# A change to a kernel

A Trainium2 kernel in raw Bass. Each change is traced through the code before it is run; then its result is given, and at the end why.

## The inputs

From the reference program:

~~~python
D_MODEL = 1024
BATCH = 1
SEQ = 512
DEPTH = 2
N_A = DEPTH // 2
N_B = DEPTH - N_A
PLE_DIM = 256
N_HEADS = 16
HEAD_DIM = 64
ROPE_DIM = 32
QK_DIM = HEAD_DIM + ROPE_DIM
Q_LORA = 384
KV_LORA = 256
MIX_WIDTH = N_HEADS * HEAD_DIM
MLA_IN = Q_LORA + KV_LORA + ROPE_DIM + MIX_WIDTH
SB_IN = 2 * MIX_WIDTH
ROPE_THETA = 10000.0
Q_BLOCK = 128
EPS = 1e-6
N_A_LAYERS = DEPTH // 2
N_B_LAYERS = DEPTH - N_A_LAYERS
CHUNK = 128
A_EXPAND = 2
A_WIDTH = A_EXPAND * D_MODEL
A_GROUPS = 16
A_GROUP_DIM = A_WIDTH // A_GROUPS
N_Q_HEADS = D_MODEL // HEAD_DIM
N_KV_HEADS = max(1, N_Q_HEADS // 8)
Q_PER_KV = N_Q_HEADS // N_KV_HEADS
B_WIDTH = N_Q_HEADS * HEAD_DIM
KV_WIDTH = N_KV_HEADS * HEAD_DIM
WINDOW = 128
EPS_2 = 1e-5
_drawn_inputs = setup_inputs
def setup_inputs(seed=0):
    out = dict(first_inputs(seed))
    for name, value in second_inputs(seed + 1).items():
        if name != "x":
            out[name + "_2"] = value
    return out
def setup_inputs(seed=0):
    import zlib
    import numpy as np
    out = dict(_drawn_inputs(seed))
    spreads = {}
    factors = {'mla_ln_g': 8.0,
     'mla_q_norm_g': 8.0,
     'mla_kv_norm_g': 8.0,
     'mla_q_head_g': 8.0,
     'mla_k_head_g': 8.0,
     'kv_ln_g': 8.0,
     'sb_ln_g': 8.0,
     'a_norm_g_2': 8.0,
     'a_ln_g_2': 31.36,
     'a_ln_b_2': 28.855,
     'a_bs_2': 8.0,
     'kv_norm_g_2': 23.258,
     'b_kv_2': 19.404,
     'b_norm_g_2': 21.512,
     'b_bq_2': 8.0,
     'b_sinks_2': 182.264,
     'final_norm_g_2': 20.359}
    for name, (base, spread) in spreads.items():
        noise = np.random.default_rng([zlib.crc32(name.encode()), seed]).standard_normal(out[name].shape)
        drawn = base * np.exp(spread * noise) if base else spread * noise
        out[name] = __import__('jax').numpy.asarray(drawn.astype(out[name].dtype))
    for name, factor in factors.items():
        out[name] = (out[name] * factor).astype(out[name].dtype)
    return out
~~~

## The kernel

This version passes the check below. Parts that the changes do not touch are left out, as marked.

~~~python
import numpy as np
from contextlib import ExitStack
import concourse.bass as bass
from concourse import mybir
F32 = mybir.dt.float32
F32R = mybir.dt.float32r
I32 = mybir.dt.int32
ALU = mybir.AluOpType
ACT = mybir.ActivationFunctionType
AX = mybir.AxisListType
P = 128
T = 512
# ... lines 13 to 15 left out
HEADS = 16
PAIRS = HEADS // 2
HD = 64
# ... lines 19 to 33 left out
def constants():
# ... lines 35 to 37 left out
    inv_swa = (np.float32(10000.0) ** (-np.arange(0, HD, 2, dtype=np.float32) / np.float32(HD))).astype(np.float32)
    ang = (np.arange(T, dtype=np.float32)[:, None] * inv_swa[None, :]).astype(np.float32)
    cos, sin = np.cos(ang), np.sin(ang)
    cos2 = np.concatenate([cos, cos], 1).reshape(MB, P, HD).transpose(1, 0, 2).reshape(P, MB * HD)
    sin2 = np.concatenate([-sin, sin], 1).reshape(MB, P, HD).transpose(1, 0, 2).reshape(P, MB * HD)
# ... lines 43 to 65 left out
class Chain:
# ... lines 67 to 78 left out
    def end(self, count):
        assert self.n - self.n0 == self.per, (self.n - self.n0, self.per)
        self.n, self.off = self.n0 + self.per * count, 0
# ... lines 82 to 85 left out
def build(nc, ctx, ins, out, cols):
    sems = {}
    def S(name):
        if name not in sems:
            sems[name] = ctx.enter_context(nc.semaphore(name))
        return sems[name]
# ... lines 92 to 107 left out
    SGM = at[0]
# ... lines 109 to 114 left out
    ident, keep_t, inv_mla = (cst[:, slice(*cols[n])] for n in ("ident", "keep_t", "inv_mla"))
# ... lines 116 to 130 left out
    def put(name, shape, kb, dt=F32, of=None):
        off = (R2 if of is None else of) + int(kb * 1024)
        assert of is not None or off + int(np.prod(shape[1:])) * 4 <= nc.sbuf_usable_end, name
        return nc.alloc_sbuf_tensor_at(name, shape, dt, offset=off)
# ... lines 135 to 139 left out
    p_tok = put("p_tok", [P, MB, PLE], 0, of=SGM)
# ... lines 141 to 143 left out
    q_tok = put("q_tok", [P, MB, HEADS * QK], 20)
    kv_tok = put("kv_tok", [P, MB, HEADS, 2 * HD], 44)
# ... lines 146 to 149 left out
    sq_tok = put("sq_tok", [P, MB, 4 * QK], 4, of=SGM)
    qT = [put(f"qT{s}", [P, T], 10 + 2 * s) for s in range(2)]
    kT = [put(f"kT{s}", [P, T], 14 + 2 * s) for s in range(2)]
    v_pair = put("v_pair", [P, MB, P], 18)
    q_ring = [put(f"q_ring{s}", [P, MB, QK], 76 + 1.5 * s) for s in range(2)]
    k_ring = [put(f"k_ring{s}", [P, MB, QK], 79 + 1.5 * s) for s in range(2)]
    rope = put("rope", [P, 5, MB, ROPE], 82)
    head_g = put("head_g", [P, 2, QK], 76)
    rope_b = [put(f"rope_b{s}", [P, MB, ROPE], 84.5 + 0.5 * s) for s in range(2)]
# ... lines 159 to 168 stand in the diff
    a_T = [put("a_T0", [P, TRI], 80), put("a_T1", [P, TRI], 4, of=SGM)]
    v_g = put("v_g", [P, GROUPS, MB, P], 0)
    ug = put("ug", [P, GROUPS, T], 32)
    wsT = put("wsT", [P, GROUPS, P], 64)
    ws_tok = put("ws_tok", [P, GROUPS, P], 72)
    bs_all = put("bs_all", [P, GROUPS, P], 72)
    v_ring = [put(f"v_ring{s}", [P, MB, P], 80 + 2 * s) for s in range(2)] + [put(f"v_ring{2 + s}", [P, MB, P], 2 * s, of=SGM) for s in range(2)]
    ln_g, ln_b = put("ln_g", [P, GW], 0, of=SG), put("ln_b", [P, GW], 8, of=SG)
# ... lines 177 to 179 left out
    k_dup = put("k_dup", [P, MB, 2, 2 * HD], 4)
# ... lines 181 to 187 left out
    bkv_all, bq_all = put("bkv_all", [P, KVW], 82), put("bq_all", [P, D], 0, of=SGM)
    cos2, sin2 = put("cos2", [P, MB, HD], 83), put("sin2", [P, MB, HD], 84)
    sink = put("sink", [P, HEADS], 85)
# ... lines 191 to 203 left out
    q_ss, k_ss = little(HEADS, MB), little(HEADS, MB)
# ... lines 205 to 210 left out
    minus_half = little(HEADS * MB)
# ... lines 212 to 239 left out
    LINEARS = [
        Linear("mla_cq", w_in, 8, columns(0, 672, 336), True, A0, items("h_mla")),
        Linear("mla_gate", w_in, 8, columns(672, 1696), False, A0, items("h_mla")),
        Linear("q_up", ins["mla_w_q_up"][0], 3, columns(0, HEADS * QK, 4 * QK), True, CQ[:3], IQ),
# ... lines 244 to 250 left out
        Linear("sb_q", w_sb, 8, columns(0, D), False, A1, items("h_sb")),
# ... lines 252 to 260 left out
        Linear("b_gate", w_b, 8, columns(D, 2 * D), False, A0, items("h_bq")),
# ... lines 262 to 267 left out
    group_read = []
    for L in LINEARS:
        lin[L.name] = L
        L.load0, L.group0 = len(loads), n_groups
        L.read, L.read0 = read_by.get(L.name, (L.name + "_read", 0))
        for g, (c0, w) in enumerate(L.groups):
            group_read.append((L.read, L.read0 + 4 * (g + 1)))
# ... lines 275 to 282 left out
    def end_load(name):
        return lin[name].load0 + lin[name].lpg * lin[name].n
# ... lines 285 to 287 left out
    def gain(name, k=0, rows=P):
        c = GAIN[name] + k
        return gains[0:rows, c:c + 1]
# ... lines 291 to 296 left out
    W_SCORES, W_PROBS, W_OUT, W_Q = (4, 6), 0, 2, 3
# ... lines 298 to 326 left out
    def _(pe):
# ... lines 328 to 331 left out
        def group(L, g, i=None, before={}):
            G = L.group0 + g
            for l, last in ((0, "o_read"), (1, "o2_read")):
                if G == lin[f"out{l}"].group0 + 1:
                    pe.wait_ge(S(last), HEADS)
# ... lines 337 to 339 left out
            if G == lin["b_out"].group0 + 1:
                pe.wait_ge(S("ow_read"), HEADS)
            if G == lin["g_g"].group0 + 1:
                pe.wait_ge(S("sv_read"), 4 + GROUPS)
            if G in norm_bank:
                pe.wait_ge(S("rstd_ok"), norm_bank[G])
            banks = ps[4 * (G % 2):4 * (G % 2) + 4]
            if G >= 2:
                pe.wait_ge(S(group_read[G - 2][0]), group_read[G - 2][1] + (0 if i is None else 8 * i))
# ... lines 349 to 356 left out
            for k in range(L.kt):
                r = L.load0 + g * L.lpg + k // 2
                if k % 2 == 0:
                    pe.wait_ge(S("lo_ready"), (r + 1) + (0 if i is None else 2 * L.lpg * i))
# ... lines 361 to 371 left out
                if k % 2 == 1 or k == L.kt - 1:
                    mm.then_inc(S("ring_used"), 1)
        def linear(name, r=None, before={}, late={}):
            L = lin[name]
            if name in LOOPED:
                with pe.Fori(0, L.n // 2) as i:
                    for g in range(2):
                        group(L, g, i)
            else:
                for g in range(L.n):
                    group(L, g, before=late if g == L.n - 1 else {} if g else before if r is None else norm(r, L.group0))
# ... lines 383 to 388 left out
        def norm(r, G):
            bank = ps[4 * ((G + 1) % 2) + 3]
            def sums():
                if r:
                    pe.wait_ge(S(group_read[G - 1][0]), group_read[G - 1][1])
# ... lines 394 to 414 left out
        def latents(first, last):
            def do():
                G = lin["q_up"].group0
                pe.wait_ge(S(group_read[G - 2][0]), group_read[G - 2][1])
                for k in range(first, last):
# ... lines 420 to 428 left out
        def to_T(s, ring, sem, bank=7):
# ... lines 430 to 439 left out
        def mla_scores(h, s, first):
# ... lines 441 to 443 left out
            for j in reversed(range(MB)):
                b, c = QRY_BANK[j]
                n = (j + 1) * P
                pe.matmul(ps[b][:, c:c + n], qT[s][0:QK, j * P:(j + 1) * P], kT[s][0:QK, 0:n],
                          start=j != 0, stop=False, skip_group_check=True)
                pe.matmul(ps[b][:, c + j * P:c + n], ident_r[:, :], causal_r[:, :], start=False, stop=True, skip_group_check=True)\
                    .then_inc(S("s_done"), 1)
        def mla_probs_T(h, first):
# ... lines 452 to 454 left out
            for n, q in enumerate(reversed(range(MB))):
# ... lines 456 to 461 left out
        def mla_values(h, pair, first):
            pe.wait_ge(S("pT_a"), h + 1)
            pe.wait_ge(S("pT_b"), h + 1)
            pe.wait_ge(S("v_ok"), pair + 1)
            if not first:
                pe.wait_ge(S("o_read"), h)
            for j in range(MB):
                t = pe.matmul(ps[6][:, j * P:T], v_pair[:, j, :], prT[:, KEY_COL[j]:KEY_COL[j] + T - j * P],
                              start=j == 0, stop=j == MB - 1, skip_group_check=True)
            t.then_inc(S("o_done"), 1)
        def mla_pair(i, first=False, last=False):
            a, b = 2 * i, 2 * i + 1
            mla_scores(a, 0, first)
            if first:
                pe.wait_ge(S(group_read[G + 3][0]), group_read[G + 3][1])
# ... lines 477 to 482 left out
            if not last:
                mla_q(a + 2, 0)
            mla_values(a, i, first)
            if not last:
                mla_k(a + 2, 0)
            mla_probs_T(b, False)
        G = lin["kv_up"].group0
        assert G % 2 == 0
        def first_head():
            pe.wait_ge(S(group_read[G + 2][0]), group_read[G + 2][1])
# ... lines 493 to 497 left out
        mla_pair(0, first=True)
        with pe.Fori(1, PAIRS - 1) as i:
            mla_pair(i)
        mla_pair(PAIRS - 1, last=True)
        def on_the_way(l):
# ... lines 503 to 509 left out
            def spatial_weights():
                pe.wait_ge(S("o2_read"), HEADS)
# ... lines 512 to 517 left out
            if l:
                return {2: extra_inputs, 6: spatial_weights}
            return {1: lambda: mla_values(HEADS - 1, PAIRS - 1, False), 2: extra_inputs}
        pe.wait_ge(S("pT_a"), HEADS)
        linear("out0", before=on_the_way(0))
        linear("proj0")
        linear("gate0")
# ... lines 525 to 540 stand in the diff
        def sb_tails(h, s):
            for j in reversed(range(MB)):
                b, c = KEY_BANK[j]
                if j in (0, MB - 1):
                    pe.wait_ge(S("sp_done"), 2 * h + (1 if j else 2))
                for k in range(j, MB):
                    n = T - k * P
                    to = ps[3 * s + b][:, c + (k - j) * P:c + (k - j) * P + n]
                    w = neg_tri_r if k == j else neg_one_r
                    pe.matmul(to, w[:, :], sp_h[:, KEY_COL[k]:KEY_COL[k] + n], start=False, stop=False, skip_group_check=True)
                    t = pe.matmul(to, w[:, :], sp_l[:, KEY_COL[k]:KEY_COL[k] + n], start=False, stop=k == MB - 1, skip_group_check=True)
            t.then_inc(S("tail_done"), 1)
        def sb_values(h, s, pair):
            pe.wait_ge(S("a_done"), h + 1)
            pe.wait_ge(S("v2_ok"), pair + 1)
            if not (isinstance(h, int) and h < 2):
                pe.wait_ge(S("o2_read"), h - 1)
            for j in range(MB):
                t = pe.matmul(ps[6 + s][:, j * P:T], v_pair2[:, j, :], a_T[s][:, KEY_COL[j]:KEY_COL[j] + T - j * P],
                              start=j == 0, stop=j == MB - 1, skip_group_check=True)
            t.then_inc(S("o2_done"), 1)
        def sb_step(h, s, pair, scores=True):
            sb_tails(h, s)
# ... lines 564 to 590 stand in the diff
        for s in range(2):
            sb_step(HEADS - 2 + s, s, PAIRS - 1, scores=False)
        sb_values(HEADS - 1, 1, PAIRS - 1)
        linear("out1", before=on_the_way(1))
        linear("proj1")
        linear("gate1")
        linear("g_v", 2)
        linear("g_u")
        assert lin["g_g"].group0 % 2 == 0
        with pe.Fori(0, GROUPS // 4) as i:
            for s in range(4):
# ... lines 602 to 605 left out
                for c in range(MB):
                    t = pe.matmul(ps[4 + s][:, c * P:(c + 1) * P], v_ring[s][:, c, :], wsT[:, bass.ds(g, 1), :],
                                  start=c == 0, stop=c == MB - 1, skip_group_check=True)
# ... lines 609 to 613 left out
        G = lin["b_gate"].group0
        assert G % 2 == 1
        def keys_and_q():
            pe.wait_ge(S(group_read[G][0]), group_read[G][1])
# ... lines 618 to 622 left out
            win_q(0, W_SCORES[0] + 1)
# ... lines 624 to 627 left out
        def win_scores(h, s, e):
            rows = slice(HD * s, HD * s + HD)
            for n in range(MB):
                bank, c = ps[W_SCORES[s] + n // 2], (n % 2) * 256
                q = bqT[rows, n * P:(n + 1) * P]
                if n == 0:
                    pe.matmul(bank[:, P:2 * P], q, k2T[rows, e, 0:P], start=True, stop=False, skip_group_check=True)
                    pe.matmul(bank[:, P:2 * P], ident_r[:, :], window_r[:, P:2 * P], start=False, stop=True, skip_group_check=True)
                else:
                    pe.matmul(bank[:, c:c + 256], q, k2T[rows, e, (n - 1) * P:(n + 1) * P], start=n == 2, stop=False, skip_group_check=True)
                    t = pe.matmul(bank[:, c:c + 256], ident_r[:, :], window_r[:, :], start=False, stop=True, skip_group_check=True)
            t.then_inc(S("w_done"), 1)
        def win_probs_T(s):
            for j in range(MB):
                bank, c = ps[W_PROBS + j // 2], (j % 2) * 256
# ... lines 643 to 646 left out
        def win_values(h, s, e, first=False):
# ... lines 648 to 650 left out
            for j in range(MB):
                n = min(256, T - j * P)
                t = pe.matmul(ps[W_OUT][:, j * P:j * P + n], v_dup[:, e, j, :], pwT[s][:, j, 0:n],
                              start=j == 0, stop=j == MB - 1, skip_group_check=True)
            t.then_inc(S("ow_done"), 1)
        def win_q(i, bank=W_Q):
            pe.wait_ge(S("bq_ok"), i + 1)
            if not (isinstance(i, int) and i == 0):
                pe.wait_ge(S("bqT_ok"), i)
            for m in range(MB):
                t = pe.transpose(ps[bank][:, m * P:(m + 1) * P], bqr[:, m, :], ident)
            t.then_inc(S("bqT_done"), 1)
        def win_step(h, s, i, before, after, q=True):
            if after is not None:
                if s == 0:
                    pe.wait_ge(S("bqT_ok"), i + 2)
                pe.wait_ge(S("wexp_done"), h + 1)
                win_scores(h + 2, s, after)
                if s == 1 and q:
# ... lines 670 to 681 stand in the diff
            for s in range(2):
                win_step(2 * i + s, s, i, 0, 0)
        for i in range(3, PAIRS):
            for s in range(2):
                win_step(2 * i + s, s, i, (2 * i + s - 1) // 8, 1 if i < PAIRS - 1 else None, q=i < PAIRS - 2)
        pe.wait_ge(S("wexp_done"), HEADS)
        linear("b_out", before={1: lambda: win_values(HEADS - 1, 1, 1)})
        for k in range(KD):
            pe.wait_ge(S("fin_ready"), k + 1)
            if k % 4 == 0:
                G = lin["b_out"].group0 + k // 4
                pe.wait_ge(S(group_read[G][0]), group_read[G][1])
            if k == 5:
                for n, (sem, count, t) in enumerate((("acc_done", 7 * 4 + 6, acc), ("sq_done", 8 * 4 + 8, sq[1]))):
                    pe.wait_ge(S(sem), count)
                    for m in range(MB):
                        last = pe.matmul(result_bank(3, 1)[:, T - MB + m:T - MB + m + 1], t[:, m * P:(m + 1) * P], ones[:, 0:1],
                                         start=n == m == 0, stop=n == 1, skip_group_check=True)
                last.then_inc(S("norm_done"), 1)
# ... lines 701 to 705 left out
    def _(act):
        link = Chain(act, S("act_chain"))
# ... lines 708 to 712 left out
        def split(r, i=None):
# ... lines 714 to 716 left out
            turn = 0 if i is None else i
            act.wait_ge(loaded[r % 4], 16 * (r // 4 + 1) + turn * 32)
            if r >= 2:
                act.wait_ge(S("ring_used"), r - 1 + turn * 8)
            act.activation(w_hi[r % 2][:, 0:nk, 0:w], stage[r % 4][:, 0:nk, 0:w], ACT.Copy).then_inc(S("hi_ready"), 1)
        def hi(s):
# ... lines 723 to 727 left out
            else:
                act.wait_ge(S("src_ready"), source(s))
                act.activation(h, src, ACT.Copy).then_inc(S("act_hi"), 1)
        def used(name):
            act.wait_ge(S("ring_used"), end_load(name))
        def group_done(L, g, i=None):
            act.wait_ge(S("ring_used"), L.load0 + (g + 1) * L.lpg + (0 if i is None else i * 2 * L.lpg))
        def linear(name, read=None, extra=(), first=None, further=False, near=False):
            L, extra = lin[name], list(extra)
            def reads(g, banks, i=None):
                if read:
                    if L.load0 + (g + 1) * L.lpg < len(loads):
                        group_done(L, g, i)
                    for n in banks:
                        read(L, g if i is None else g + 2 * i, n, ps[4 * ((L.group0 + g) % 2) + n])
            def groups(count, i=None):
                for g in range(count):
                    for j in range(L.lpg):
                        split_to(L.load0 + g * L.lpg + j + 1, i)
                        if g and j < 2:
                            reads(g - 1, range(4) if L.lpg == 1 else range(2 * j, 2 * j + 2), i)
                        if extra:
                            extra.pop(0)()
                end = L.load0 + count * L.lpg
                split_to(end + (0 if near else 1), i)
                if first:
                    first()
                reads(count - 1, range(2), i)
                if further:
                    split_to(end + 2, i)
                reads(count - 1, range(2, 4), i)
            if name in LOOPED:
                n = 3 if further else 1 if near else 2
                split_to(L.load0 + n - 1)
                assert ahead[0] == L.load0 + n
                with act.Fori(0, L.n // 2) as i:
                    ahead[0] = L.load0 + n
                    groups(2, i)
                ahead[0] = end_load(name) + n
            else:
                groups(L.n)
            assert not extra
# ... lines 770 to 774 left out
        def chunk(t, k):
            return t[:, k, :] if isinstance(k, int) else t[:, bass.ds(k, 1), :]
        def silu_gate(L, g, n, bank):
# ... lines 778 to 780 left out
        def copy_to(t):
            def read(L, g, n, bank):
                act.activation(chunk(t, 4 * g + n), bank[:, :], ACT.Copy).then_inc(S(L.read), 1)
# ... lines 784 to 792 left out
        act.preload_act_table_set("silu_and_others")
# ... lines 794 to 801 left out
        def the_masks():
            act.wait_ge(S("masks_in"), 16)
            m0 = cols["neg_tri"][0]
            for t, name in ((neg_tri_r, "neg_tri"), (causal_r, "causal"), (strict_r, "strict_t"), (window_r, "window")):
                a, b = cols[name]
                act.activation(t[:, :], masks[:, a - m0:b - m0], ACT.Copy).then_inc(S("masks_ok"), 1)
            act.wait_ge(S("cst_in"), 16)
            act.activation(ident_r[:, :], ident, ACT.Copy).then_inc(S("masks_ok"), 1)
        def nothing():
# ... lines 811 to 815 left out
        linear("mla_cq", extra=[nothing] * 3 + [the_masks, sin_cos])
        def latent_squares():
            act.wait_ge(S("mla_cq_read"), 8)
            for m in range(MB):
                for (a, b), to in (((0, Q_LORA), lat_ss[:, m:m + 1]), ((Q_LORA, Q_LORA + KV_LORA), lat_ss[:, MB + m:MB + m + 1]),
                                   ((Q_LORA + KV_LORA, 672), kr_ss[:, m, :])):
                    last = act.activation(lat_sq[:, m, a:b], proj[:, m, a:b], ACT.Square, accum_out=to)
            last.then_inc(S("lat_sq"), 1)
# ... lines 824 to 826 left out
        linear("mla_gate", silu_gate, [latent_squares] + [nothing] * 5 + [lambda: latents(0, 3), lambda: latents(3, 5)])
# ... lines 828 to 844 left out
        def k_squares(g):
            act.wait_ge(S("kv_up_read"), MB * (g + 1))
            squares(kv_tok[:, :, 4 * g:4 * g + 4, 0:HD], 4 * HD, lin["q_up"].n + g)
        act.wait_ge(S("kr_ok"), 1)
        linear("q_up", q_read)
        def head_T(h, s, sem, to, g, ok, bank=7):
            act.wait_ge(S(sem), h + 1)
            if not (isinstance(h, int) and h < 2):
# ... lines 853 to 857 left out
        linear("kv_up", kv_read, [nothing, lambda: act.preload_act_table_set("exp_and_others"), nothing, first_head], near=True)
        def probs(h, s, first=False, between=None):
            if not first:
                act.wait_ge(S("pT_done"), h)
            for r, j in enumerate(reversed(range(MB))):
# ... lines 863 to 867 left out
                scale = q_ss[:, h, j:j + 1] if isinstance(h, int) else q_ss[:, bass.ds(h, 1), j]
                act.activation(pr[:, QRY_COL[j]:QRY_COL[j] + n], ps[b][:, c:c + n], ACT.Exp, bias=nb[:, j:j + 1],
                               scale=scale, accum_out=ssum[:, j:j + 1]).then_inc(S("exp_done"), 1)
        def probs_T(h, first=False):
# ... lines 872 to 874 left out
            act.activation(prT[:, 0:T], ps[3][:, :], ACT.Copy).then_inc(S("pT_a"), 1)
        def o_hi(pair, buf, sem, name):
            act.wait_ge(S(sem), 2 * pair + 2)
            act.activation(chunk(buf, pair), tmp[0][:, :], ACT.Copy).then_inc(S("act_hi"), 1)
        def mla_pair(i, first=False, last=False):
# ... lines 880 to 884 left out
            hs = slice(2 * i, 2 * i + 2) if isinstance(i, int) else bass.ds(2 * i, 2)
            act.activation(v_pair[:, :, :].rearrange("p m (a d) -> p m a d", a=2), kv_tok[:, :, hs, HD:2 * HD], ACT.Copy)\
# ... lines 887 to 892 left out
            probs(b, 1, between=None if last else lambda: head_T(a + 2, 0, "qT_done", qT, "q", "qT_ok"))
            if not last:
                head_T(a + 2, 0, "kT_done", kT, "k", "kT_ok")
            probs_T(b)
        mla_pair(0, first=True)
        with act.Fori(1, PAIRS - 1) as i:
            mla_pair(i)
        mla_pair(PAIRS - 1, last=True)
# ... lines 901 to 919 left out
        def rest_of_layer(l, r, after):
            linear(f"out{l}", x_hi(l), [nothing, lambda: extra_inputs(l)])
# ... lines 922 to 931 left out
        linear("sh_k", None, [nothing] * 3 + [hi_two("h_sb", t) for t in range(4)])
        linear("sh_v", normed_rows(v_sh, 1))
        linear("sb_gate", silu_gate)
        def soft(h, s, first=False):
            done = []
            for p, (parts_, a, b) in enumerate(PIECES):
                act.wait_ge(S("z_done"), 2 * h + (p + 1))
                if not first:
                    act.wait_ge(S("sp_done"), 2 * (h - 1))
                for bank, c, n in parts_:
                    t = act.activation(sp[s][:, c:c + n], ps[3 * s + bank][:, 0:n], ACT.Abs)
                done.append(link.mark(t))
            for p, (_, a, b) in enumerate(PIECES):
                link.wait(done[p])
                done[p] = link.mark(act.activation(sp[s][:, a:b], sp[s][:, a:b], ACT.Exp, scale=-1.0))
            for p, (_, a, b) in enumerate(PIECES):
                link.wait(done[p])
                act.activation(sp[s][:, a:b], sp[s][:, a:b], ACT.Ln, bias=1.0).then_inc(S("soft_done"), 1)
        def weights(h, s, first=False):
            act.wait_ge(S("tail_done"), h + 1)
            if not first:
                act.wait_ge(S("o2_done"), h - 1)
            for b, (c, n) in enumerate(((0, T), (T, 384), (896, 384))):
                t = act.activation(a_T[s][:, c:c + n], ps[3 * s + b][:, 0:n], ACT.Exp)
            t.then_inc(S("a_done"), 1)
        def sb_values(i, first=False):
            if not first:
# ... lines 959 to 986 stand in the diff
        def v_read(L, g, n, bank):
            if g == 0 and n == 0:
                act.wait_ge(S("nrm_ok"), 3)
            act.activation(v_g[:, 4 * g:4 * g + 4, n, :], bank[:, :].rearrange("p (g d) -> p g d", g=4), ACT.Identity,
                           scale=nrm[:, n:n + 1]).then_inc(S(L.read), 1)
        def g_silu(L, g, n, bank):
# ... lines 993 to 997 left out
            for m in (n - 1, n):
                act.wait_ge(S("src_ready"), 4 * g + (m + source(first_item["y"])))
                act.activation(chunk(yh, 4 * g + m), tmp[m % 2][:, :], ACT.Copy).then_inc(S("act_hi"), 1)
        linear("g_v", v_read)
        linear("g_u", near=True)
        act.wait_ge(S("v_done"), 2 * MB)
        with act.Fori(0, GROUPS // 4) as i:
            for s in range(4):
                g = 4 * i + s
                act.wait_ge(S("sv_free"), g + 1)
                act.activation(v_ring[s][:, :, :], v_g[:, bass.ds(g, 1), :, :], ACT.Copy).then_inc(S("vr_ok"), 1)
        act.preload_act_table_set("silu_and_others")
        linear("g_g", g_silu, further=True)
        def x_square(r, after=None):
# ... lines 1012 to 1020 left out
        linear("b_q", None, [nothing] * 3 + [hi_two("h_bkv", t) for t in range(4)])
        linear("b_kv")
        def win_q(i, first=False, bank=W_Q):
            act.wait_ge(S("bqT_done"), i + 1)
            if not first:
                act.wait_ge(S("w_done"), 2 * i)
            act.activation(bqT[:, :], ps[bank][:, :], ACT.Copy, scale=HD ** -0.5).then_inc(S("bqT_ok"), 1)
        def win_probs(h, s):
            act.wait_ge(S("wnb_done"), h + 1)
            if not (isinstance(h, int) and h < 2):
                act.wait_ge(S("wT_done"), h - 1)
            for n in range(MB):
                a = P if n == 0 else 0
                c = (n % 2) * 256
                act.activation(pw[s][:, n, a:256], ps[W_SCORES[s] + n // 2][:, c + a:c + 256], ACT.Exp, bias=nb_w[s][:, n:n + 1],
                               accum_out=ssum_w[s][:, n:n + 1])
            act.activation(es_w[s], es_w[s], ACT.Exp).then_inc(S("wexp_done"), 1)
        def win_probs_T(h, s):
            act.wait_ge(S("wT_done"), h + 1)
            if not (isinstance(h, int) and h < 2):
                act.wait_ge(S("ow_done"), h - 1)
            flat = pwT[s][:, :, :].rearrange("p j c -> p (j c)")
            act.activation(flat[:, 0:T], ps[W_PROBS][:, :], ACT.Copy)
            act.activation(flat[:, T:T + 384], ps[W_PROBS + 1][:, 0:384], ACT.Copy).then_inc(S("pwT_ok"), 1)
        def win_pair(i, first=False, second_last=False, last=False):
            a, b = 2 * i, 2 * i + 1
            win_probs(b, 1)
# ... lines 1048 to 1050 left out
            if not last:
                win_probs(a + 2, 0)
                if not second_last:
                    win_q(i + 2)
            win_probs_T(b, 1)
        def keys_and_q():
            for e in range(2):
# ... lines 1058 to 1065 stand in the diff
        win_pair(PAIRS - 2, second_last=True)
        win_pair(PAIRS - 1, last=True)
        split_to(lin["b_out"].load0 + 1)
        o_hi(PAIRS - 1, a0h, "ow_read", "o_b")
        linear("b_out", x_square(4))
        act.wait_ge(S("nrm_ok"), 5)
        for h in range(2):
# ... lines 1073 to 1077 left out
    def _(dve):
        link = Chain(dve, S("dve_chain"))
# ... lines 1080 to 1084 left out
        def split(r, i=None):
# ... lines 1086 to 1088 left out
            dve.wait_ge(S("hi_ready"), r + 1 + (0 if i is None else 8 * i))
            dve.tensor_tensor(w_lo[r % 2][:, 0:nk, 0:w], stage[r % 4][:, 0:nk, 0:w], w_hi[r % 2][:, 0:nk, 0:w], ALU.subtract)\
               .then_inc(S("lo_ready"), 1)
        def lo(s):
# ... lines 1093 to 1095 left out
            if name in ROUND:
                dve.scalar_tensor_tensor(l, xT[:, k, :], gain(name, k), h, ALU.mult, ALU.subtract).then_inc(S("act_lo"), 1)
            else:
                dve.tensor_tensor(l, src, h, ALU.subtract).then_inc(S("act_lo"), 1)
# ... lines 1100 to 1102 left out
        def group_done(L, g, i=None):
            dve.wait_ge(S("ring_used"), L.load0 + (g + 1) * L.lpg + (0 if i is None else i * 2 * L.lpg))
        def linear(name, read=None, extra=(), then=None, first=None, further=False, near=False):
            L, extra = lin[name], list(extra)
            def reads(g, banks, i=None):
                if read:
                    if L.load0 + (g + 1) * L.lpg < len(loads):
                        group_done(L, g, i)
                    at = g if i is None else g + 2 * i
                    for n in banks:
                        read(L, at, n, ps[4 * ((L.group0 + g) % 2) + n])
                        if then and n % 2:
                            then(at, n - 1)
            def groups(count, i=None):
                for g in range(count):
                    for j in range(L.lpg):
                        split_to(L.load0 + g * L.lpg + j + 1, i)
                        if g and j < 2:
                            reads(g - 1, range(4) if L.lpg == 1 else range(2 * j, 2 * j + 2), i)
                        if extra:
                            extra.pop(0)()
                end = L.load0 + count * L.lpg
                split_to(end + (0 if near else 1), i)
                if first:
                    first()
                reads(count - 1, range(2), i)
                if further:
                    split_to(end + 2, i)
                reads(count - 1, range(2, 4), i)
            if name in LOOPED:
                n = 3 if further else 1 if near else 2
                split_to(L.load0 + n - 1)
                assert ahead[0] == L.load0 + n
                with dve.Fori(0, L.n // 2) as i:
                    ahead[0] = L.load0 + n
                    groups(2, i)
                ahead[0] = end_load(name) + n
            else:
                groups(L.n)
            assert not extra
        def chunk(t, k):
            return t[:, k, :] if isinstance(k, int) else t[:, bass.ds(k, 1), :]
# ... lines 1145 to 1165 left out
        def nothing():
            pass
        def normed_to(t, r, scale=None):
            def read(L, g, n, bank):
                dve.wait_ge(S("rstd_ok"), r + 1)
                k = 4 * g + n
                to = t[n % 2][:, :] if isinstance(t, list) else chunk(t, k)
                if isinstance(t, list):
                    dve.wait_ge(S("sgm_free"), k + 1)
                if scale is None:
# ... lines 1176 to 1274 left out
        G = lin["kv_up"].n - 1
        linear("kv_up", head_sums(k_ss, 4 * HD, "k", (G,)), near=True)
        dve.wait_ge(S("q_ss_ok"), 4)
        def maxima(h):
# ... lines 1279 to 1282 left out
            last = None
            for r, j in enumerate(reversed(range(MB))):
# ... lines 1285 to 1289 left out
                last = (j, n)
# ... lines 1291 to 1297 left out
        def probs_T(h, first=False):
# ... lines 1299 to 1303 left out
        def o_gate(h, s, pair, bank, done, read, name):
            dve.wait_ge(S(done), h + 1)
            dve.wait_ge(S("act_lo"), pair + first_item[name])
            rows = slice(HD * s, HD * s + HD)
            g = sg[rows, pair, :] if isinstance(pair, int) else sg[rows, bass.ds(pair, 1), :]
            dve.tensor_tensor(tmp[0][rows, :], bank[rows, :], g, ALU.mult).then_inc(S(read), 1)
        def o_lo(pair, h, l, name):
            dve.wait_ge(S("act_hi"), pair + (first_item[name] + 1))
            dve.tensor_tensor(chunk(l, pair), tmp[0][:, :], chunk(h, pair), ALU.subtract).then_inc(S("act_lo"), 1)
        def mla_pair(i, first=False):
# ... lines 1314 to 1328 left out
        mla_pair(0, first=True)
# ... lines 1330 to 1362 left out
        def rest_of_layer(l, r, after, meanwhile=nothing):
# ... lines 1364 to 1379 left out
        def soft(h, s, first=False):
            done = []
            for p, (parts_, a, b) in enumerate(PIECES):
                dve.wait_ge(S("soft_done"), 2 * h + (p + 1))
                for bank, c, n in parts_:
                    t = dve.scalar_tensor_tensor(sp[s][:, c:c + n], ps[3 * s + bank][:, 0:n], 0.0, sp[s][:, c:c + n], ALU.max, ALU.add)
                link(t)
                if not first and p == 0:
                    dve.wait_ge(S("tail_done"), h)
                link(dve.tensor_copy(sp_h[:, a:b], sp[s][:, a:b]))
                dve.tensor_tensor(sp_l[:, a:b], sp[s][:, a:b], sp_h[:, a:b], ALU.subtract).then_inc(S("sp_done"), 1)
        def sb_pair(i, first=False, second=False):
            a, b = 2 * i, 2 * i + 1
            if not first:
                soft(a, 0)
                if not second:
                    o_lo(i - 2, a0h, a0l, "o_sb")
                o_gate(a - 2, 0, i - 1, ps[6], "o2_done", "o2_read", "o_sb")
            soft(b, 1)
            if not first:
                o_gate(a - 1, 1, i - 1, ps[7], "o2_done", "o2_read", "o_sb")
        linear("sb_q", normed_to(qT_sb, 1, HD ** -0.5), [nothing] * 7 + [lambda: soft(0, 0, first=True)], near=True)
        dve.wait_ge(S("sg_ready"), 16)
        sb_pair(0, first=True)
        sb_pair(1, second=True)
# ... lines 1405 to 1436 left out
        def two_gated(g, n):
# ... lines 1438 to 1446 left out
            for s, k in enumerate(ks):
                dve.wait_ge(S("act_hi"), k + (first_item["y"] + 1))
                dve.tensor_tensor(chunk(yl, k), tmp[s][:, :], chunk(yh, k), ALU.subtract).then_inc(S("act_lo"), 1)
        linear("g_u", normed_to(ug, 2), [v_moments] + [v_normed(m) for m in range(MB)], near=True)
        dve.wait_ge(S("bs_in"), 16)
        with dve.Fori(0, GROUPS // 4) as i:
            for s in range(4):
                g = 4 * i + s
                dve.wait_ge(S("sv_free"), g + 5)
                bias = bs_all[:, bass.ds(g, 1), :].to_broadcast([P, MB, P])
                dve.tensor_tensor(v_g[:, bass.ds(g, 1), :, :], ps[4 + s][:, :].rearrange("p (c t) -> p c t", c=MB), bias, ALU.add)\
# ... lines 1458 to 1460 left out
        def add_x(r, after=None):
# ... lines 1462 to 1475 left out
        linear("b_q", normed_rows(bq_tok, bq_all), [nothing, nothing, norm(3, 1e-5, "b_q")] + [lo_two("h_bkv", t) for t in range(4)])
        linear("b_kv", normed_rows(bkv_tok, bkv_all))
        def win_maxima(h, s):
# ... lines 1479 to 1482 left out
            link(dve.tensor_scalar(nb_w[s], mx, (sink[:, h:h + 1] if isinstance(h, int) else sink[:, bass.ds(h, 1)]), -1.0, ALU.max, ALU.mult))
            dve.tensor_scalar(es_w[s], nb_w[s], (sink[:, h:h + 1] if isinstance(h, int) else sink[:, bass.ds(h, 1)]), None, ALU.add).then_inc(S("wnb_done"), 1)
# ... lines 1485 to 1492 left out
        def win_pair(i, first=False, last=False):
            a, b = 2 * i, 2 * i + 1
            win_normalize(a, 0)
            if not last:
# ... lines 1497 to 1500 left out
            if not last:
# ... lines 1502 to 1504 left out
        linear("b_gate", normed_to(sg, 3), [nothing] * 7 + [lambda: win_maxima(0, 0)], near=True)
        win_maxima(1, 1)
        dve.wait_ge(S("sg_ready"), 24)
        win_pair(0, first=True)
        with dve.Fori(1, PAIRS - 1) as i:
            link.begin(i, 1, 8)
            win_pair(i)
        link.end(PAIRS - 2)
        win_pair(PAIRS - 1, last=True)
        split_to(lin["b_out"].load0 + 1)
        o_gate(HEADS - 1, 1, PAIRS - 1, ps[W_OUT], "ow_done", "ow_read", "o_b")
# ... lines 1516 to 1523 left out
    def _(pool):
        link = Chain(pool, S("pool_chain"))
# ... lines 1526 to 1529 left out
        for w, name in enumerate(("mla_q_head_g", "mla_k_head_g")):
# ... lines 1531 to 1540 left out
        def chunk(t, k):
            return t[:, k, :] if isinstance(k, int) else t[:, bass.ds(k, 1), :]
# ... lines 1543 to 1559 left out
        def mla_head(h, s, first=False):
            if not first:
                pool.wait_ge(S("kT_done"), h - 1)
            one = isinstance(h, int)
            q = q_tok[:, :, h * QK:(h + 1) * QK] if one else q_tok[:, :, bass.ds(h * QK, QK)]
            k = kv_tok[:, :, h, 0:HD] if one else kv_tok[:, :, bass.ds(h, 1), 0:HD]
            r = k_ss[:, h, :] if one else k_ss[:, bass.ds(h, 1), :]
            r = r.rearrange("p (m o) -> p m o", o=1) if one else r.rearrange("p o m -> p m o")
            pool.tensor_copy(q_ring[s][:, :, 0:HD], q[:, :, 0:HD])
            rotate(q_ring[s][:, :, HD:QK], q[:, :, HD:QK], 0, s, "qk_ring")
            pool.tensor_tensor(k_ring[s][:, :, 0:HD], k, r.to_broadcast([P, MB, HD]), ALU.mult)
            pool.tensor_tensor(k_ring[s][:, :, HD:QK], rope[:, 4, :, :], r.to_broadcast([P, MB, ROPE]), ALU.mult)\
# ... lines 1572 to 1577 left out
        for g in range(2, 4):
            head_root(k_ss, "k_ss", g)
        pool.wait_ge(S("k_ss_ok"), 4)
        with pool.Fori(2, PAIRS) as i:
            link.begin(i, 2, 2)
            for s in range(2):
                mla_head(2 * i + s, s)
# ... lines 1585 to 1615 stand in the diff
        pool.dma_start(ln_b[:, :], ins["a_ln_b_2"][0].partition_broadcast(P)).then_inc(S("ln_in"), 16)
        root(nrm, MB, "nrm_in", 3, "nrm_ok")
        pool.wait_ge(S("ws_T"), 4)
        pool.dma_start(bs_all[:, :, :].rearrange("p g t -> p (g t)"), ins["a_bs_2"][0].rearrange("g t -> (g t)").partition_broadcast(P))\
            .then_inc(S("bs_in"), 16)
        root(bn_rs, MB, "bn_in", 1, "bn_ok")
# ... lines 1622 to 1637 left out
        def rotate_pair(src):
# ... lines 1639 to 1642 left out
            pool.tensor_tensor(r, src, table(cos2, 0, HD), ALU.mult)
            pool.tensor_tensor(t[:, :, :, 0:32], src[:, :, :, 32:HD], table(sin2, 0, 32), ALU.mult)
            link(pool.tensor_tensor(t[:, :, :, 32:HD], src[:, :, :, 0:32], table(sin2, 32, HD), ALU.mult))
# ... lines 1646 to 1649 left out
        for half in range(2):
            pool.tensor_tensor(k_dup[:, :, :, half * HD:(half + 1) * HD], r, t, ALU.add).then_inc(S("kv_dup"), 1)
        for half in range(2):
            pool.tensor_copy(v_dup[:, :, :, half * HD:(half + 1) * HD].rearrange("p e m d -> p m e d"),
# ... lines 1654 to 1657 left out
        def win_rotate(i):
            if not (isinstance(i, int) and i == 0):
                pool.wait_ge(S("bqT_done"), i)
            r, t = rotate_pair((bq_tok[:, :, i * P:(i + 1) * P] if isinstance(i, int) else bq_tok[:, :, bass.ds(i * P, P)]).rearrange("p m (e d) -> p m e d", e=2))
            pool.tensor_tensor(bqr[:, :, :], bqr[:, :, :], bq_t[:, :, :], ALU.add).then_inc(S("bq_ok"), 1)
        def win_o_lo(i):
            pool.wait_ge(S("act_hi"), i + (first_item["o_b"] + 1))
            pool.tensor_tensor(chunk(a0l, i), tmp[0][:, :], chunk(a0h, i), ALU.subtract).then_inc(S("act_lo"), 1)
        win_rotate(0)
        with pool.Fori(1, 3) as i:
            link.begin(i, 1, 1)
            win_rotate(i)
        link.end(2)
        with pool.Fori(3, PAIRS) as i:
# ... lines 1672 to 1674 left out
        link.end(PAIRS - 3)
# ... lines 1676 to 1682 left out
def kernel(**inputs):
# ... lines 1684 to 1689 left out
    for name in ("mla_q_head_g", "mla_k_head_g"):
        gains += [np.reshape(inputs[name], -1)[:HD], np.ones(P - HD, inputs[name].dtype)]
# ... lines 1692 to 1699 left out
~~~

## The check

Each version is built for the chip and then run in the instruction-level simulator with its race detector on. The run must end, and the outputs must be finite and agree with the reference within bounds. A version can fail by a data race, a semaphore race, a deadlock, NaN or inf, wrong values, a read of memory that it has not written, or a refusal by the build. The simulator fills memory that was never written with NaN and refuses most reads of bytes that still belong to an earlier tile. The race detector takes semaphore waits and drains, with what follows from them, as order. Queue order serves between TensorE's matmuls and transposes, except in the row-tile case below; on another engine it does not order a compute instruction's write after an earlier compute instruction's read, whatever the distance. It also counts as data races, when nothing orders them, two engines on one PSUM bank and 32-partition quadrant, reads included; two matmuls from different row tiles of one tiling mode into one bank and quadrant; and two Pool instructions in which different Q7 cores both read or both write the same 16 partitions, the cores being counted from each operand's start partition. A wait on an engine's compute instruction covers its earlier compute instructions. Most reads of SBUF or PSUM bytes last written under another tensor's name are refused, padding included.

## Change 1, to the kernel above

~~~diff
--- before.py
+++ after.py
@@ -159,10 +159,16 @@
     kT_sh = put("kT_sh", [P, KD, T], 32)
     v_sh = put("v_sh", [P, MB, D], 48)
     qT_sb = put("qT_sb", [P, KD, T], 64)
-    kq_h = [put(f"kq_h{s}", [P, T], 12 + 2 * s, F32R) for s in range(2)]
-    kq_l = [put(f"kq_l{s}", [P, T], 28 + 2 * s, F32R) for s in range(2)]
-    kq0_h = [put(f"kq0_h{s}", [P, T], 2 * s, F32R, of=SGM) for s in range(2)]
-    kq0_l = [put(f"kq0_l{s}", [P, T], 4 + 2 * s, F32R, of=SGM) for s in range(2)]
+    k_both = [put(f"k_both{s}", [P, T], 12 + 2 * s, F32R) for s in range(2)]
+    q_both = [put(f"q_both{s}", [P, T], 28 + 2 * s, F32R) for s in range(2)]
+    q_low = put("q_low", [P, T], 26, F32R)
+    KQ = k_both, q_both, q_low
+    k_both0 = [put(f"k_both0{s}", [P, T], 2 * s, F32R, of=SGM) for s in range(2)]
+    q_both0 = [put(f"q_both0{s}", [P, T], 4 + 2 * s, F32R, of=SGM) for s in range(2)]
+    q_low0 = put("q_low0", [P, T], 8, F32R, of=SGM)
+    KQ0 = k_both0, q_both0, q_low0
+    def head_rows(s, other=False):
+        return slice(HD * (s ^ other), HD * (s ^ other) + HD)
     v_pair2 = put("v_pair2", [P, MB, P], 10)
     sp = [put(f"sp{s}", [P, TRI], 5 * s) for s in range(2)]
     sp_h, sp_l = put("sp_h", [P, TRI], 16, F32R), put("sp_l", [P, TRI], 21, F32R)
@@ -525,16 +531,15 @@
         linear("sh_k", 1)
         linear("sh_v")
         linear("sb_gate")
-        def sb_scores(h, s, kq_h, kq_l):
+        def sb_scores(s, kq):
+            kb, qb, ql = kq[0][s], kq[1][s], kq[2]
             for j in reversed(range(MB)):
                 b, c = KEY_BANK[j]
                 n = T - j * P
                 bank = ps[3 * s + b]
-                rows = slice(HD * s, HD * s + HD)
                 kk, qq = slice(j * P, (j + 1) * P), slice(j * P, T)
-                pe.matmul(bank[:, c:c + n], kq_h[0][rows, kk], kq_h[1][rows, qq], start=j != 2, stop=False, skip_group_check=True)
-                pe.matmul(bank[:, c:c + n], kq_h[0][rows, kk], kq_l[1][rows, qq], start=False, stop=False, skip_group_check=True)
-                pe.matmul(bank[:, c:c + n], kq_l[0][rows, kk], kq_h[1][rows, qq], start=False, stop=False, skip_group_check=True)
+                pe.matmul(bank[:, c:c + n], kb[:, kk], qb[:, qq], start=j != 2, stop=False, skip_group_check=True)
+                pe.matmul(bank[:, c:c + n], kb[head_rows(s), kk], ql[head_rows(s), qq], start=False, stop=False, skip_group_check=True)
                 t = pe.matmul(bank[:, c:c + P], ident_r[:, :], strict_r[:, :], start=False, stop=False, skip_group_check=True)
                 if j < 2:
                     t.then_inc(S("z_done"), 1)
@@ -564,27 +569,32 @@
             sb_values(h - 1, 1 - s, pair if s else pair - 1)
             if scores:
                 pe.wait_ge(S("kq_ok"), h + 3)
+                pe.wait_ge(S("q_twice"), h + 3)
                 pe.wait_ge(S("a_done"), h + 1)
-                sb_scores(h + 2, s, kq_h, kq_l)
+                sb_scores(s, KQ)
         G = lin["sb_q"].group0
         assert G % 2 == 0
         def first_scores():
             pe.wait_ge(S(group_read[G][0]), group_read[G][1])
-            pe.wait_ge(S("kq_ok"), 2)
-            sb_scores(0, 0, kq0_h, kq0_l)
+            pe.wait_ge(S("kq_ok"), 1)
+            pe.wait_ge(S("q_twice"), 1)
+            sb_scores(0, KQ0)
         linear("sb_q", late={6: first_scores})
         sb_tails(0, 0)
         read, n = group_read[G + 1]
         pe.wait_ge(S(read), n - 2)
-        sb_scores(1, 1, kq0_h, kq0_l)
+        pe.wait_ge(S("kq_ok"), 2)
+        pe.wait_ge(S("q_twice"), 2)
+        sb_scores(1, KQ0)
         pe.wait_ge(S(read), n)
         sb_values(0, 0, 0)
         for h in range(2):
             if h:
                 sb_tails(h, h)
             pe.wait_ge(S("kq_ok"), h + 3)
+            pe.wait_ge(S("q_twice"), h + 3)
             pe.wait_ge(S("a_done"), h + 1)
-            sb_scores(h + 2, h, kq_h, kq_l)
+            sb_scores(h, KQ)
         with pe.Fori(1, PAIRS - 1) as i:
             for s in range(2):
                 sb_step(2 * i + s, s, i)
@@ -670,12 +680,15 @@
                     win_q(i + 2)
             if before is not None:
                 win_values(h - 1, 1 - s, before, first=isinstance(h, int) and h == 1)
+            if before is None:
+                pe.wait_ge(S(read), n)
             pe.wait_ge(S("pw_ok"), h + 1)
             win_probs_T(s)
         linear("b_gate", late={4: keys_and_q, 6: first_scores})
         win_scores(1, 1, 0)
-        pe.wait_ge(S(group_read[G + 1][0]), group_read[G + 1][1])
-        win_q(1)
+        read, n = group_read[G + 1]
+        pe.wait_ge(S(read), n - 3)
+        win_q(1, W_PROBS)
         win_step(0, 0, 0, None, 0)
         win_step(1, 1, 0, 0, 0)
         with pe.Fori(1, 3) as i:
@@ -959,28 +972,44 @@
                 act.wait_ge(S("o2_done"), 2 * i)
             vs = v_sh[:, :, i * P:(i + 1) * P] if isinstance(i, int) else v_sh[:, :, bass.ds(i * P, P)]
             act.activation(v_pair2[:, :, :], vs, ACT.Copy).then_inc(S("v2_ok"), 1)
-        def sb_pair(i, first=False, last=False):
+        def q_twice(pair, s, kq):
+            q = qT_sb[head_rows(s), pair, :] if isinstance(pair, int) else qT_sb[head_rows(s), bass.ds(pair, 1), :]
+            act.activation(kq[1][s][head_rows(s, True), :], q, ACT.Copy).then_inc(S("q_twice"), 1)
+        def sb_pair(i, first=False, second_last=False, last=False):
             a, b = 2 * i, 2 * i + 1
+            if first:
+                act.wait_ge(S("ring_used"), end_load("sb_q"))
+                for s in range(2):
+                    q_twice(1, s, KQ)
             weights(a, 0, first)
             sb_values(i, first)
+            if not first and not last:
+                act.wait_ge(S("z_done"), 4 * i + 4)
+                q_twice(i + 1, 1, KQ)
             if first:
                 soft(b, 1, first)
             if not last:
                 soft(a + 2, 0)
             weights(b, 1, first)
+            if not last and not second_last:
+                act.wait_ge(S("z_done"), 4 * i + 6)
+                q_twice(i + 2, 0, KQ)
             if not first:
                 o_hi(i - 1, a0h, "o2_read", "o_sb")
             if not last:
                 soft(b + 2, 1)
         def first_soft():
+            act.wait_ge(S("sb_q_read"), 4)
+            for s in range(2):
+                q_twice(0, s, KQ0)
             act.preload_act_table_set("natural_log_exp_and_others")
-            soft(0, 0, first=True)
-        linear("sb_q", extra=[nothing] * 7 + [first_soft], near=True)
+        linear("sb_q", extra=[nothing] * 6 + [first_soft, lambda: soft(0, 0, first=True)], near=True)
         sb_pair(0, first=True)
-        with act.Fori(1, PAIRS - 1) as i:
+        with act.Fori(1, PAIRS - 2) as i:
             link.begin(i, 1, 8)
             sb_pair(i)
-        link.end(PAIRS - 2)
+        link.end(PAIRS - 3)
+        sb_pair(PAIRS - 2, second_last=True)
         sb_pair(PAIRS - 1, last=True)
         o_hi(PAIRS - 1, a0h, "o2_read", "o_sb")
         rest_of_layer(1, 2, "h_g")
@@ -1058,8 +1087,8 @@
                 act.wait_ge(S("k2_T"), e + 1)
                 act.activation(k2T[:, e, :], ps[W_SCORES[1] + e][:, :], ACT.Copy).then_inc(S("k2_ok"), 1)
             win_q(0, first=True, bank=W_SCORES[0] + 1)
-        linear("b_gate", silu_gate, [nothing] * 6 + [keys_and_q, lambda: win_probs(0, 0)], near=True)
-        win_q(1)
+        linear("b_gate", silu_gate, [nothing] * 6 + [keys_and_q, lambda: win_probs(0, 0)], near=True, first=lambda: win_q(1, bank=W_PROBS))
+        act.preload_act_table_set("exp_and_others")
         win_pair(0, first=True)
         with act.Fori(1, PAIRS - 2) as i:
             win_pair(i)
@@ -1585,31 +1614,35 @@
         link.end(PAIRS - 2)
         root(nrm, MB, "nrm_in", 2, "nrm_ok")
         pool.wait_ge(S("x_new"), 16)
-        def kq_parts(to_h, to_l, pair, rows, done):
+        def kq_parts(pair, s, kq):
+            kb, qb, ql = kq[0][s], kq[1][s], kq[2]
             def of_pair(t, cs=slice(0, T)):
-                return t[rows, pair, cs] if isinstance(pair, int) else t[rows, bass.ds(pair, 1), cs]
-            for n, t in enumerate((kT_sh, qT_sb)):
-                last = pool.tensor_copy(to_h[n][rows, :], of_pair(t))
+                return t[head_rows(s), pair, cs] if isinstance(pair, int) else t[head_rows(s), bass.ds(pair, 1), cs]
+            for t, h in ((kT_sh, kb), (qT_sb, qb)):
+                last = pool.tensor_copy(h[head_rows(s), :], of_pair(t))
             link(last)
-            for n, t in enumerate((kT_sh, qT_sb)):
+            for t, h, l in ((kT_sh, kb, kb[head_rows(s, True), :]), (qT_sb, qb, ql[head_rows(s), :])):
                 for c in (T // 2, 0):
                     cs = slice(c, c + T // 2)
-                    last = pool.tensor_tensor(to_l[n][rows, cs], of_pair(t, cs), to_h[n][rows, cs], ALU.subtract)
-            last.then_inc(S("kq_ok"), done)
+                    last = pool.tensor_tensor(l[:, cs], of_pair(t, cs), h[head_rows(s), cs], ALU.subtract)
+            last.then_inc(S("kq_ok"), 1)
         pool.wait_ge(S("sh_k_read"), 8)
         pool.wait_ge(S("sb_q_read"), 4)
-        kq_parts(kq0_h, kq0_l, 0, slice(0, P), 2)
+        for s in range(2):
+            kq_parts(0, s, KQ0)
         pool.wait_ge(S("ring_used"), end_load("sb_q"))
-        kq_parts(kq_h, kq_l, 1, slice(0, P), 2)
+        for s in range(2):
+            kq_parts(1, s, KQ)
         pool.wait_ge(S("z_done"), 4)
         extra_input(1)
         with pool.Fori(2, PAIRS) as i:
             link.begin(i, 2, 2)
             for s in range(2):
                 pool.wait_ge(S("z_done"), 4 * i + (2 * s - 2))
-                kq_parts(kq_h, kq_l, i, slice(HD * s, HD * s + HD), 1)
+                kq_parts(i, s, KQ)
         link.end(PAIRS - 2)
         pool.wait_ge(S("kq_ok"), HEADS)
+        pool.wait_ge(S("q_twice"), HEADS)
         pool.dma_start(ws_tok[:, :, :], ins["a_ws_2"][0].rearrange("g t s -> t g s")).then_inc(S("ws_in"), 16)
         pool.wait_ge(S("o2_read"), HEADS)
         pool.dma_start(ln_g[:, :], ins["a_ln_g_2"][0].partition_broadcast(P)).then_inc(S("ln_in"), 16)
~~~

### Trace

1. Hunks in order.
 - Buffers: `kq_*` becomes `k_both` (R2 12-16 KB), `q_both` (28-32), `q_low` (26-28). The first pair gets `k_both0` (SGM 0-4), `q_both0` (4-8), `q_low0` (8-10).
 - PE `sb_scores`: three 64-row matmuls become one 128-row and one 64-row, in banks 3s to 3s+2. New waits on `q_twice`.
 - PE window part: `win_q(1, W_PROBS)` uses bank 0 after `n - 3`. The wait for `n` moves into `win_step`.
 - ACT: `q_twice`, a peeled `sb_pair(PAIRS - 2)`, and `first_soft` split over two extras.
 - ACT `b_gate`: `win_q(1)` passed as `first`, then a table preload.
 - Pool: `kq_parts` per head, with outputs in the other half. An extra wait before the `ws_tok` DMA.

2. Space. TRI is 1280 floats (512+384+256+128), 5 KB. `sp` 0-10, `v_pair2` 10-12, `k_both` 12-16, `sp_h` 16-21, `sp_l` 21-26, `q_low` 26-28, `q_both` 28-32, `kT_sh` from 32. No overlap. In SGM, `sq_tok` already reached 4-10, so `q_low0` stays within a range used before. `a_T[1]` (4-9) overlaps `q_both0` and `q_low0`. It is written by `weights(1)` after `tail_done` 2, and PE issues those tails after scores 0 and 1, whose operands are then consumed. `p_tok` over `k_both0` waits for `z_done` 4.

3. Arithmetic for s=0. `kb` rows 0-63 hold k_hi and rows 64-127 hold k - k_hi. `qb` rows 0-63 hold q_hi from Pool, and rows 64-127 hold the same q through an ACT Copy into F32R. The 128-row product is k_hi·q_hi + k_lo·q_hi, and the second matmul adds k_hi·q_lo from `ql[head_rows(s)]`. These are the three old terms. For s=1 the halves swap. Every row read has a writer under its own name.

4. PSUM flags. `start=j != 2` stays on the first matmul. j=3 opens the bank that j=2 shares, and j=1 and j=0 open their own. Do the row tiles collide? Row use is 128, 64 at 64s, then 128 with the identity. The 64-row mode has only one row tile per bank set, since s=0 uses banks 0-2 and s=1 uses 3-5. The stated rule concerns different row tiles of one mode, so none meet.

5. Operand legality. ACT reads partitions 64s and writes 64(1-s). Pool `tensor_tensor` has both inputs at 64s and output at 64(1-s). The Trainium skill's VectorE page only asks two SBUF inputs to share a quadrant, and they do here on Pool. Starts at 0 or 64 with 64 partitions fit. Pool cores count from each operand's start. `k_both[s]` rows 64s are always written from start 64s, the others always from start 64(1-s), and reads of `h` use the writing start. `link(last)` stands between write and read. Within `kq_parts` each block of 16 partitions thus meets the same core every time.

6. Pool reuse. `kq_parts(2, 0)` waits for `z_done` 6. Head h ends at 2h+2, so head 2 is finished. `kq_parts(2, 1)` waits for 8, head 3. Last trip, i=7: 26 is head 12 and 28 is head 13, the previous users. `q_low` is shared, but by disjoint rows. Chain: one link per call, two per trip, matching `begin(i, 2, 2)`. `kq_ok` counts 2+2+12=16=HEADS.

7. `q_twice` count. `first_soft` gives heads 0 and 1 (2). `sb_pair(0)` gives heads 2, 3 and then 4 (5). `sb_pair(1)` gives 5, 6 (7). `sb_pair(5)` gives 13, 14 (15). `sb_pair(6)` gives only 15 (16). Pair 7 gives none. Heads rise in order, so `q_twice >= h + 3` means head h+2. Reuse: head 2i+3 overwrites 2i+1, done at 4i+4; head 2i+4 overwrites 2i+2, done at 4i+6. Both match the waits.

8. Is `qT_sb` written before ACT reads it? Pairs 0-3 come from group 0, covered by `sb_q_read` 4. Pair 4 is first read in `sb_pair(2)` after `z_done` 14. PE issued that after waiting for all of group 1 at `pe.wait_ge(S(read), n)`. After the phase, `ws_tok` (72-80) overlaps `qT_sb` (64-80), and the added `q_twice` HEADS wait protects those reads.

9. Can the new `z_done` waits lock? Middle trip i=1: `weights(2)` needs `tail_done` 3, and PE runs tails 2 after scores 3, so `z_done` 8 is already due. `soft(4)` needs scores 4, which need `a_done` 3 and `q_twice` 5, both given. `z_done` 10 is scores 4, already met. Scores 5 need `q_twice` 6, given earlier in the pair, and `a_done` 4, given by `weights(3)`. The last pairs repeat this.

10. Start-up. At extra index 6 ACT has split seven loads of `sb_q` and waits for `sb_q_read` 4. DVE reads group 0 at j=0 and 1 of group 1, needing no later split. PE enters `first_scores` under key 6, after k=5, whose load is the seventh. ACT then signals `q_twice` 2, splits the eighth and reaches `soft(0, 0)`. The extras still number eight. No cycle. `q_twice(1, s, KQ)` waits for the end of `sb_q`, the guard Pool uses for the same bytes.

11. Who used SGM 4-8 just before ACT writes `q_both0`? The rest of the SGM aliases and `silu_gate` are left out. ACT waits for `sb_q_read` 4, whereas Pool formerly made this write behind `sh_k_read` 8 as well. The printed aliases (`sq_tok`, MLA; `a_T[1]`, later) give no reader still in flight. This stays a small open risk.

12. ACT chain. The loop runs 1..5, five trips, and `link.end(PAIRS - 3)` is 5. Each pair has two `soft` calls of four marks, 8. `q_twice` adds none. The peeled pair 6 marks in plain code. Agrees.

13. Window part. G is odd, so group G+1 occupies banks 0-3, read by DVE (`normed_to(sg, 3)`) in order 0 to 3. `n - 3` means bank 0 has been read, so the transpose into bank 0 is ordered and DVE's other reads are elsewhere. ACT's `win_q(1, bank=W_PROBS)` waits for `bqT_done` 2 and `w_done` 2. PE supplies both after `b_gate`, whose last splits precede `first()`. PE needs DVE's read, and that does not need ACT's later silu. `win_step(0, ...)` waits for `bqT_ok` 2, so ACT has read bank 0, and for `n` before `win_probs_T` writes banks 0 and 1. Bank 2 and bank 3 are written only in step 1. `read, n` are reassigned before the call. No cycle and no collision.

14. The preload of `exp_and_others` follows the silu reads. Exp and Copy follow it, and the Trainium skill's ScalarE page lists exp in that set with copy in every set.

15. Weighing. No certain fault appears. The riskiest new access is ACT's write of the second q half while PE may still read the tile, closed by `act.wait_ge(S("z_done"), 4 * i + 6)` and its 4i+4 partner. What remains is the unseen SGM history in step 11. The forecast is a pass.

Verdict before the run: it passes the check (chance of passing: 83 in 100).

### Result

The version passed the check.

## Why change 1 passed

A near version failed with a data race:

~~~text
RaceCondition: Single-core race (core 0)
WRITE(ws_tok_136) without proper synchronization with prior op READ(qT_sb_115) which is Activation instruction #515, but this WRITE is only synchronized with Activation instructions through #514. The current op is SDMA packets on SWDGE queue 0 (qPoolDynamic) engines 0,1,2,3,4,5,6,7,8,9,10,11,12,13,14,15 (#4 on engine 0).
Prior Instruction I-7702 : ACT Activation out=[dt.float32r@q_both0_118_set+32768:[[512, 64], [1, 512]]] in=[dt.float32@qT_sb_115_set:R[Activation_tmp_7700][[4096, 64], [1, 512]], 0, 1, 0] func=ActivationFunctionType.Copy  update:S[q_twice]++1
[cut]
~~~

From that version to this one:

~~~diff
--- before.py
+++ after.py
@@ -1643,4 +1643,5 @@
         link.end(PAIRS - 2)
         pool.wait_ge(S("kq_ok"), HEADS)
+        pool.wait_ge(S("q_twice"), HEADS)
         pool.dma_start(ws_tok[:, :, :], ins["a_ws_2"][0].rearrange("g t s -> t g s")).then_inc(S("ws_in"), 16)
         pool.wait_ge(S("o2_read"), HEADS)
~~~

The change gives ACT new reads of `qT_sb`: `q_twice` copies each head's rows. `qT_sb` occupies 64-80 KB of R2 and `ws_tok` 72-80 KB, so Pool's `ws_tok` DMA overwrites pairs 4 to 7. `pool.wait_ge(S("kq_ok"), HEADS)` covers only Pool's own reads. `pool.wait_ge(S("q_twice"), HEADS)` covers ACT's. The count closes at 2 + 3 + 5·2 + 1 = 16, so the wait needs the last copy.

The near version lacks exactly that wait. Its message names the pair: WRITE of `ws_tok_136` against READ of `qT_sb_115` by Activation #515, an `update:S[q_twice]++1`, synchronized only through #514.

The printed waits explain the gap. Pool's last `z_done` wait is 28, head 13. PE issued those scores after `q_twice` 14 and `a_done` 12. ACT's next copy is head 14, `q_twice(7, 0, KQ)` on the loop's last trip. The register operand and the 64-partition output in `q_both0` at +32768 fit that copy, so #515 is likely head 14. Head 15's copy would be just as unordered (not run by itself).

The deciding rule comes from the check and the message: a write needs semaphore order after another engine's read of the same bytes. Inside the loop, the `z_done` waits at 4i+4 and 4i+6 protect the `q_both` halves.

On a chip. No chip run of this version is shown, and a pass in the simulator leaves that open.

The trace in hindsight. The forecast was right. Step 8 decided it: it set `ws_tok` (72-80) against `qT_sb` (64-80) and closed the overlap with the `q_twice` HEADS wait. Step 7 supplied the count of 16 that makes this wait cover every copy. Step 15 ranked the reuse of the `q_both` halves as the riskiest access, while the near run failed at the one in step 8. Recounted, step 10 miscounts the splits: the printed `assert ahead[0] == L.load0 + n` after `split_to(L.load0 + n - 1)` means that at extra index 6 `split_to(L.load0 + 7)` has already split all eight loads of `sb_q`, and index 7 splits the first load after them. The finding of no cycle survives. Step 5's output start of 64(1-s) holds only for the k subtraction; the q one writes `q_low` from 64s, which also keeps each block on one core. The pass settles, for the simulator, the open doubt of step 11 about earlier users of SGM 4-8. Step 10 placed the key 6 callback "after k=5", step 12 took four marks per `soft`, and step 13 took DVE's read as independent of ACT's silu; these rested partly on left-out lines.

To carry over. When a change gives another engine its own reads of a buffer, find the later write that reuses those bytes under another name and check that it waits for the new reader's full count, as well as the old reader's.
